# A change to a kernel

A Trainium2 kernel in raw Bass for eight cores. Each change is traced through the code before it is run; then its result is given, and at the end why.

## The inputs

From the reference program:

~~~python
D_MODEL = 1024
BATCH = 8
SEQ = 2048
DEPTH = 1
DEC_BATCH = 8
DEC_SEQ = 64
PAST_LEN = 4096
CHUNK = 64
Q_BLOCK = 128
H_A = 4
DK_A = 64
DV_A = 2 * DK_A
W_A = H_A * DV_A
H_B = 4
DK_B = 128
DV_B = 128
W_B = H_B * DV_B
QK_A = H_A * 2 * DK_A
QK_B = H_B * DK_B
W_IN = 2 * QK_A + 2 * W_A + 2 * QK_B + 2 * W_B + 2 * D_MODEL
EPS = 1e-6
def setup_inputs(seed: int = 0) -> dict:
    key = jax.random.key(seed)
    ks = jax.random.split(key, 20)
    f32 = jnp.float32
    nrm = lambda k, shape: jax.random.normal(k, shape, f32)
    return {
        "x_prompt": nrm(ks[0], (BATCH, SEQ, D_MODEL)),
        "x_sample": nrm(ks[1], (DEC_BATCH, DEC_SEQ, D_MODEL)),
        "cache_k_diff": nrm(ks[2], (DEPTH, DEC_BATCH, PAST_LEN, H_A, 2, DK_A)),
        "cache_v_diff": nrm(ks[3], (DEPTH, DEC_BATCH, PAST_LEN, H_A, DV_A)),
        "state_ret": nrm(ks[4], (DEPTH, DEC_BATCH, H_B, DK_B, DV_B)),
        "norm_g": 1.0 + 0.02 * nrm(ks[5], (DEPTH, D_MODEL)),
        "w_in": nrm(ks[6], (DEPTH, D_MODEL, W_IN)) * D_MODEL ** -0.5,
        "b_gate": 0.01 * nrm(ks[7], (DEPTH, 2, D_MODEL)),
        "qn_g": 1.0 + 0.02 * nrm(ks[8], (DEPTH, DK_A)),
        "kn_g": 1.0 + 0.02 * nrm(ks[9], (DEPTH, DK_A)),
        "lam_q1": 0.1 * nrm(ks[10], (DEPTH, DK_A)),
        "lam_k1": 0.1 * nrm(ks[11], (DEPTH, DK_A)),
        "lam_q2": 0.1 * nrm(ks[12], (DEPTH, DK_A)),
        "lam_k2": 0.1 * nrm(ks[13], (DEPTH, DK_A)),
        "subln_g": 1.0 + 0.02 * nrm(ks[14], (DEPTH, DV_A)),
        "w_o_diff": nrm(ks[15], (DEPTH, W_A, D_MODEL)) * W_A ** -0.5,
        "w_o_ret": nrm(ks[16], (DEPTH, W_B, D_MODEL)) * W_B ** -0.5,
        "w_out": nrm(ks[17], (DEPTH, D_MODEL, D_MODEL)) * D_MODEL ** -0.5,
    }
~~~

## The kernel

This version passes the check below. Parts that the changes do not touch are left out, as marked.

~~~python
import math
from contextlib import ExitStack
import numpy as np
import concourse.bass as bass
import concourse.mybir as mybir
from concourse.bass_utils import run_bass_kernel_spmd
F32 = mybir.dt.float32
BF = mybir.dt.bfloat16
AF = mybir.ActivationFunctionType
ALU = mybir.AluOpType
AX = mybir.AxisListType
D = 1024
SEQ = 2048
NS = 64
# ... lines 15 to 22 left out
class Signals:
# ... lines 24 to 35 left out
    def up(self, name, *key, by=1):
        sem = self.sem(name)
        self.value[name] += by
        assert key not in self.at_key, key
        self.at_key[key] = (name, self.value[name])
        return sem
    def at(self, *key):
        if self.counted is None:
            return self.sem("uncounted"), 1
        name, value = self.counted[key]
        return self.sem(name), value
def blk_info(b):
# ... lines 48 to 54 stand in the diff
BLOCKS_B = list(range(9, 17))
def bias_cols():
    p = np.arange(128, dtype=np.float64)
    cols, index = [], {}
    for h in range(4):
        for m in range(-2, 16):
            index[("pp", h, m)] = len(cols)
            cols.append(SLOPES[h] * (p - 128.0 * m - 192.0))
        for j in range(32):
            index[("sp", h, j)] = len(cols)
            cols.append(SLOPES[h] * (128.0 * j + p - (PAST + 32.0)))
        index[("sd", h)] = len(cols)
        cols.append(SLOPES[h] * (p - 32.0))
    return np.stack(cols, axis=1).astype(np.float32), index
def const_tables():
    p = np.arange(128)[:, None]
    q = np.arange(128)[None, :]
    same, later = (p // 64) == (q // 64), (p // 64) > (q // 64)
# ... lines 73 to 76 left out
    for h in range(4):
        T[:, h, :] = np.where(later, NEG, np.where(same & (p > q), 2.0 * SLOPES[h] * (q - p), 0.0))
        ahead = np.where(p > q, 2.0 * (p - q) - 128.0, -128.0)
        Dm[:, h, :] = np.where(later, 0.0, np.exp(ahead * LOGG[h]))
# ... lines 81 to 86 stand in the diff
        self.nbank = {"p": 0, "f": 0, "c": 0}
    def add(self, *step):
        self.steps.append(step)
    def bank(self, kind):
        n = self.nbank[kind]
        self.nbank[kind] += 1
        return 2 + n % 4 if kind == "p" else 6 + n % 2
    def projections(self):
# ... lines 95 to 98 left out
        for b in range(3):
            self.add("proj", b, "q", self.bank("p"))
        self.add("xtr", 3, 1)
        for b in range(3):
            self.add("proj", b, "k", self.bank("p"))
        self.add("norm", 4)
        self.add("xtr", 4, 0)
        for b in range(3):
            self.add("proj", b, "v", self.bank("p"))
            self.add("qktr", b)
        for b in range(3, 17):
            if b + 2 <= 16:
                self.add("norm", b + 2)
            self.add("proj", b, "q", self.bank("p"))
            if b > 3:
                self.add("qktr", b - 1)
            self.add("proj", b, "k", self.bank("p"))
            if b + 2 <= 16:
# ... lines 117 to 136 stand in the diff
            if b:
# ... lines 138 to 239 stand in the diff
def make_plan():
    plan = Plan()
    plan.projections()
    plan.middle()
    plan.output()
    return plan.steps
def build_program():
    steps = make_plan()
    counted = None
    for _ in range(2):
        nc = bass.Bass("TRN2", target_bir_lowering=False)
        with ExitStack() as stack:
            sig = Signals(nc, stack, counted)
            bias_tab = _write_program(nc, sig, steps)
        counted = sig.at_key
    return nc, bias_tab
def _write_program(nc, sig, steps):
    bias_tab_np, BI = bias_cols()
    NBC = bias_tab_np.shape[1]
    up, at = sig.up, sig.at
    def din(name, shape):
        return nc.dram_tensor(name, list(shape), F32, kind="ExternalInput").ap()
    def dout(name, shape):
        return nc.dram_tensor(name, list(shape), F32, kind="ExternalOutput").ap()
# ... lines 264 to 292 left out
    def rows(whole, own, b):
        return own if b == 0 else whole[(b - 1) * 128:b * 128, :]
# ... lines 295 to 299 left out
    KVQ = sb("KVQ", [128, 8192 + 16 * 520 + 8192], BF)
# ... lines 301 to 306 left out
    r32 = sb("r32", [128, 4, 128], F32)
# ... lines 308 to 336 left out
    V = KVQ[:, 8192:16512].rearrange("p (b h e) -> p b h e", b=16, h=4)
# ... lines 338 to 377 left out
    t2 = [ar2.take(384, F32) for _ in range(2)]
# ... lines 379 to 383 left out
    Rb = [ar2.take(512) for _ in range(2)]
# ... lines 385 to 394 left out
    u2 = [ar2.take(512, F32) for _ in range(2)]
    yb.append(ar2.take(512, F32))
    def unit_keys(u, j):
        first = TILES[u[1]][0]
# ... lines 399 to 401 left out
    def tensor_program(e):
        emptied = {}
        passed = {}
        def need(*key):
            sem, value = at(*key)
            if passed.get(sem.name, 0) < value:
                e.wait_ge(sem, value)
                passed[sem.name] = value
# ... lines 410 to 413 left out
        def mm_tm(bk, b, Wt):
            c0, nt = blk_info(b)
# ... lines 416 to 427 left out
        def proj(b, what, bk):
            c0, nt = blk_info(b)
# ... lines 430 to 452 left out
        def scores(step, pair, pt):
# ... lines 454 to 457 left out
            if u[0] == "p":
                h = u[2]
                c0, nq = unit_keys(u, j)
                first = TILES[u[1]][0]
# ... lines 462 to 492 left out
        def values(step, pt, last):
            u, j = step
            p = ptile[pt]
            started = j == Plan.unit_steps(u)[0]
            if started:
                take(4, "out_sum", u)
                take(5, "out_sum", u)
            need("exp", u, j)
            if u[0] == "p":
                h = u[2]
                c0, nq = unit_keys(u, j)
                need("V", j)
                for c in range(2):
                    for qi in range(c0 // 128, nq // 128):
                        ins = e.matmul(banks[4 + c][:, qi * 129:(qi + 1) * 129],
                                       lhsT=p[:, c * 384 + qi * 128:c * 384 + (qi + 1) * 128], rhs=V[:, j - 1, h, 0:129],
                                       start=(started and qi == 0), stop=(last and qi == nq // 128 - 1),
                                       skip_group_check=True)
            elif u[1] < 8:
                need("vc", u[1])
                need("vc_ones")
                for h in range(4):
                    ins = e.matmul(banks[4 + h // 2][:, (h % 2) * 129:(h % 2 + 1) * 129],
                                   lhsT=p[:, h * 128:(h + 1) * 128], rhs=vc[:, j, h, 0:129],
                                   start=(started and h % 2 == 0), stop=(last and h % 2 == 1), skip_group_check=True)
            else:
                need("V", 0)
                for h in range(4):
                    ins = e.matmul(banks[4 + h // 2][:, (h % 2) * 129:(h % 2 + 1) * 129],
                                   lhsT=p[0:NS, h * 128:(h + 1) * 128], rhs=V_s[0:NS, h, 0:129], start=(h % 2 == 0),
                                   stop=(h % 2 == 1), skip_group_check=True)
            ins.then_inc(up("values_mm", "pv_mm", u, j), 1)
        def ct(g, i, bk):
# ... lines 526 to 532 left out
            ins.then_inc(up("fill_mm", "ct", g, i), 1)
        def za(b, bk):
# ... lines 535 to 538 left out
        def rq(g, h, bk):
            c0, nq = (0, NS) if g == 0 else (NS + 256 * (g - 1), 256)
# ... lines 541 to 546 left out
        def rk(b, bk):
# ... lines 548 to 550 left out
        def rv(b, bk):
# ... lines 552 to 554 left out
        def rz(b, bk):
            take(bk, "szb", b)
            need("w", "rz", 0)
            mm_tm(bk, b, Wrz).then_inc(up("fill_mm", "rz_mm", b), 1)
        def rt(b, bk):
# ... lines 560 to 568 left out
        def rs(b, bk):
# ... lines 570 to 577 left out
        def ru(b, bk):
# ... lines 579 to 585 left out
        def ro(b, bk):
# ... lines 587 to 599 left out
        def out_tr(bk, b, out, own):
            c0, nt = blk_info(b)
            for h in range(4):
                gated = own[0:nt, h * 128:(h + 1) * 128] if b == 0 else out[:, h, c0:c0 + 128]
                ins = e.transpose(out=banks_bf[bk][:, h * 128:h * 128 + nt], in_=gated, identity=ident[0:nt, 0:nt])
            return ins
        def rb(b, bk):
            take(bk, "obT", b)
            need("gated_b", b)
            out_tr(bk, b, obT, gate_s[1]).then_inc(up("fill_mm", "rb_mm", b), 1)
        def oa(b, bk):
# ... lines 611 to 617 stand in the diff
            need("w", "gate", fb // 2)
            cols = slice((fb % 2) * 128, (fb % 2) * 128 + 128)
            for c in range(8):
                ins = e.matmul(banks[base][:, 0:n], lhsT=Wgate[fb // 2][:, c, cols], rhs=XNT[:, c, c0:c0 + n],
                               start=(c == 0), stop=(c == 7))
            ins.then_inc(up("gate_mm", "ga_mm", fb, t), 1)
            take(base + 1, "tgb", fb, t)
            cols = slice(256 + (fb % 2) * 128, 256 + (fb % 2) * 128 + 128)
            for c in range(8):
# ... lines 627 to 632 stand in the diff
                need("w", "oab", i, fb // 4)
                for b in range(17):
                    if fb == 0 and blk_info(b)[0] < c0 + n and sum(blk_info(b)) > c0:
                        need("oaT" if i == 0 else "obT", b)
                for c in range(4):
                    ins = e.matmul(banks[base + 2 + i][:, 0:n], lhsT=Wt[fb // 4][:, c, cols], rhs=src[:, c, c0:c0 + n],
                                   start=(c == 0), stop=(c == 3))
                ins.then_inc(up("gate_mm", what + "_mm", fb, t), 1)
        def out(b, pair):
            c0, nt = blk_info(b)
            need("mT", 7, 2 if b in BLOCKS_A else 4)
            for half in range(2):
                take(2 * pair + half, "y", b, half)
                need("w", "out", half)
                for c in range(8):
                    ins = e.matmul(banks[2 * pair + half][0:nt, :], lhsT=mT[:, c, c0:c0 + nt],
# ... lines 649 to 655 stand in the diff
            if kind in do:
                do[kind](*args)
    tanh_order = [(s[0], s[1]) for s in steps if s[0] in ("za", "rz")]
    silu_key = {"za": "sza", "rz": "szb"}
    tanh_before = {tanh_order[i]: (silu_key[tanh_order[i - 1][0]], tanh_order[i - 1][1]) for i in range(1, 34)}
    exp_back = {scores_in[i]: scores_in[i - 3] for i in range(3, len(scores_in))}
    gate_order = [(s[1], s[2]) for s in steps if s[0] == "gate"]
    gate_back = {gate_order[i]: gate_order[i - 2] for i in range(2, len(gate_order))}
    out_order = [s[1] for s in steps if s[0] == "out"]
    normed_order = ["sf" if s[0] == "sf" else s[1] for s in steps
                    if s[0] == "sf" or (s[0] == "finish" and s[1][0] == "p")]
    def slot(u):
        return normed_order.index(u) % 2
    def scalar_program(e):
        state = {"sq": 0, "gate": 0}
# ... lines 671 to 684 left out
        def proj(b, what, bk):
            nt = blk_info(b)[1]
            if what == "v":
                e.wait_ge(*at("v_mm", b))
                if b >= 2:
                    e.wait_ge(*at("v_out", b - 2))
                    e.wait_ge(*at("V", b - 2))
# ... lines 692 to 715 left out
        def scores(step, pair, pt):
            u, j = step
            p = ptile[pt]
            two = psall[:, pair * 1024:(pair + 1) * 1024].rearrange("p (c n) -> p c n", c=2)
            if step in exp_back:
                e.wait_ge(*at("pv_mm", *exp_back[step]))
            e.wait_ge(*at("s_mm", u, j))
            if u[0] == "p":
                c0, nq = unit_keys(u, j)
                col = BI[("pp", u[2], TILES[u[1]][0] - j)]
                ins = e.activation(out=p[:, 0:768].rearrange("p (c n) -> p c n", c=2)[:, :, c0:nq], in_=two[:, :, c0:nq],
                                   func=AF.Exp, bias=btab[:, col:col + 1], scale=1.0)
            elif u[1] < 8:
                for h in range(4):
                    col = BI[("sp", h, 4 * u[1] + j)]
                    ins = e.activation(out=p[:, h * 128:(h + 1) * 128].rearrange("p (c n) -> p c n", c=2),
                                       in_=two[:, :, h * 64:(h + 1) * 64], func=AF.Exp, bias=btab[:, col:col + 1], scale=1.0)
            else:
                for h in range(4):
                    col = BI[("sd", h)]
                    ins = e.activation(out=p[0:NS, h * 128:(h + 1) * 128].rearrange("p (c n) -> p c n", c=2),
                                       in_=two[0:NS, :, h * 64:(h + 1) * 64], func=AF.Exp, bias=btab[0:NS, col:col + 1],
                                       scale=1.0)
            ins.then_inc(up("exp", "exp", u, j), 1)
# ... lines 740 to 746 left out
        def za(b, bk):
            gate_tanh("za", "za_mm", b, bk)
        def rz(b, bk):
            gate_tanh("rz", "rz_mm", b, bk)
        def rq(g, h, bk):
# ... lines 752 to 756 left out
            elif h == 0:
                e.wait_ge(*at("ro_mm", 2 * g - 2))
            e.activation(out=qbT[:, h, 0:nq], in_=banks[bk][:, 0:nq], func=AF.Copy).then_inc(up("qbT", "qbT", g, h), 1)
        def rv(b, bk):
# ... lines 761 to 765 left out
        def ro(b, bk):
            nt = blk_info(b)[1]
            e.wait_ge(*at("ro_mm", b))
            if b:
                e.wait_ge(*at("gated_b", b - 1))
            e.activation(out=oc[0][0:nt, :], in_=banks[bk][0:nt, 0:384], func=AF.Copy)
            e.activation(out=oc[1][0:nt, :], in_=banks[bk][0:nt, 384:512], func=AF.Copy).then_inc(up("oc", "oc", b), 1)
        def oa(b, bk):
            c0, nt = blk_info(b)
            e.wait_ge(*at("oa_mm", b))
            e.mul(out=oaT[:, :, c0:c0 + nt], in_=banks_bf[bk][:, 0:512].rearrange("p (h t) -> p h t", h=4)[:, :, 0:nt],
                  mul=gsub[:, 0:1]).then_inc(up("oaT", "oaT", b), 1)
        def gate(fb, t, half):
            n = OUT_TILES[t][1]
            i = state["gate"] % 2
# ... lines 781 to 787 stand in the diff
            e.activation(out=tga[i][:, 0:n], in_=banks[4 * half][:, 0:n], func=AF.Tanh, bias=bgh[:, fb:fb + 1],
                         scale=0.5).then_inc(up("gate", "tga", fb, t), 1)
            e.wait_ge(*at("gb_mm", fb, t))
            if (fb, t) in gate_back:
                e.wait_ge(*at("u2", *gate_back[(fb, t)]))
            e.activation(out=tgb[i][:, 0:n], in_=banks[4 * half + 1][:, 0:n], func=AF.Tanh, bias=bgh[:, 8 + fb:9 + fb],
                         scale=0.5).then_inc(up("gate", "tgb", fb, t), 1)
        do = {"norm": norm, "proj": proj, "qktr": qktr, "scores": scores, "za": za, "rz": rz, "rq": rq, "rv": rv,
              "ro": ro, "oa": oa, "gate": gate}
        e.wait_ge(*at("ssx"))
        e.activation(out=rsx[:, 17:18], in_=epscol[:, 0:1], func=AF.Ln)
        for kind, *args in steps:
            if kind in do:
                do[kind](*args)
    def vector_program(e):
        state = {"sq": 0, "gate": 0, "out": 0, "junk": None}
        for b in range(17):
            e.memset(V[:, b - 1, :, 128:129] if b else V_s[:, :, 128:129], 1.0)
# ... lines 806 to 840 left out
        def xtr(b, bk):
            c0, nt = blk_info(b)
            e.wait_ge(*at("x_tr", b))
            e.tensor_copy(out=XNT[:, :, c0:c0 + nt], in_=banks_bf[bk].rearrange("p (k t) -> p k t", k=8)[:, :, 0:nt]
                          ).then_inc(up("XNT", "XNT", b), 1)
        def proj(b, what, bk):
# ... lines 847 to 881 left out
        def silu(b, bk, own, out, th):
            c0, nt = blk_info(b)
# ... lines 884 to 887 left out
            return e.scalar_tensor_tensor(out=out[:, :, c0:c0 + 128], in0=tanh.rearrange("p (h d) -> p h d", h=4),
                                          scalar=1.0, in1=banks[bk].rearrange("p (h d) -> p h d", h=4), op0=ALU.add,
                                          op1=ALU.mult)
        def za(b, bk):
            silu(b, bk, gate_s[0], oaT, ("za_th", b)).then_inc(up("silu", "sza", b), 1)
        def rz(b, bk):
            silu(b, bk, gate_s[1], obT, ("rz_th", b)).then_inc(up("silu", "szb", b), 1)
        def rk(b, bk):
# ... lines 896 to 901 stand in the diff
                e.wait_ge(*at("k_out", 16))
            else:
                e.wait_ge(*at("ru_mm", b - 1))
            e.tensor_tensor(out=khat[0:nt, :].rearrange("p (h d) -> p h d", h=4),
# ... lines 906 to 908 left out
        def rt(b, bk):
# ... lines 910 to 916 left out
        def rs(b, bk):
# ... lines 918 to 923 left out
                            op=ALU.mult).then_inc(up("sd", "sd", b), 1)
        def ru(b, bk):
            e.wait_ge(*at("ru_mm", b))
            if b == 0:
                e.wait_ge(*at("Rb", 0))
            elif b == 1:
                e.wait_ge(*at("r_s_out"))
            elif b > 2:
                e.wait_ge(*at("Rb", b))
            if b == 1:
                e.tensor_copy(out=r32[:].rearrange("p h e -> p (h e)"), in_=banks[bk]).then_inc(up("r32", "r32", b), 1)
                return
            for h in range(4):
                ins = e.scalar_tensor_tensor(out=r32[:, h, :], in0=r32[:, h, :], scalar=math.exp(128 * LOGG[h]),
# ... lines 938 to 945 left out
        def ro(b, bk):
# ... lines 947 to 957 left out
        def gated_b(b):
            c0, nt = blk_info(b)
            e.wait_ge(*at("brs", b))
            for h in range(4):
                gated = gate_s[1][0:nt, h * 128:(h + 1) * 128] if b == 0 else obT[:, h, c0:c0 + 128]
                ins = e.scalar_tensor_tensor(out=gated, in0=och[h][0:nt, :], scalar=brs[0:nt, h:h + 1], in1=gated,
                                             op0=ALU.mult, op1=ALU.mult)
            ins.then_inc(up("b_norm", "gated_b", b), 1)
        def rb(b, bk):
            c0, nt = blk_info(b)
            e.wait_ge(*at("rb_mm", b))
            e.tensor_copy(out=obT[:, :, c0:c0 + nt],
                          in_=banks_bf[bk][:, 0:512].rearrange("p (h t) -> p h t", h=4)[:, :, 0:nt]
                          ).then_inc(up("obT", "obT", b), 1)
        def ct(g, i, bk):
            e.wait_ge(*at("ct", g, i))
# ... lines 974 to 977 left out
        def squares(u, o, n, nt):
            i = slot(u)
            if state["junk"]:
                e.wait_ge(*at(*state["junk"]))
            state["junk"] = ("oss", u)
            for m in range(n):
                ins = e.scalar_tensor_tensor(out=junk[0:nt, m, :], in0=o(m), scalar=1.0, in1=o(m), op0=ALU.mult, op1=ALU.mult,
                                             accum_out=oss[0:nt, i, m:m + 1])
            ins.then_inc(up("a_norm", "oss", u), 1)
        def gated_a(u):
            i = slot(u)
            e.wait_ge(*at("ors", u))
            if u == "sf":
# ... lines 991 to 994 left out
            else:
                for m, b in enumerate(TILES[u[1]]):
                    c0 = blk_info(b)[0]
                    gated = oaT[:, u[2], c0:c0 + 128]
                    ins = e.scalar_tensor_tensor(out=gated, in0=t2[i][:, m * 128:(m + 1) * 128],
                                                 scalar=ors[:, i, m:m + 1], in1=gated, op0=ALU.mult, op1=ALU.mult)
            ins.then_inc(up("a_norm", "gated_a", u), 1)
        def finish(u):
            if u[0] == "s":
                return finish_cache(u)
            t, h = u[1], u[2]
            blks = TILES[t]
            n = len(blks)
            e.wait_ge(*at("pv_mm", u, blks[-1]))
            i = slot(u)
            if normed_order.index(u) >= 2:
                e.wait_ge(*at("gated_a", normed_order[normed_order.index(u) - 2]))
            both = psall[:, 2048:3072].rearrange("p (c x) -> p c x", c=2)[:, :, 0:n * 129].rearrange(
                "p c (n e) -> p c n e", e=129)
            e.reciprocal(out=zinv[:, :, 0:n], in_=both[:, :, :, 128]).then_inc(up("a_norm", "zinv", u), 1)
            e.wait_ge(*at("zinv", u))
            t3 = t2[i][:, 0:n * 128].rearrange("p (n e) -> p n e", e=128)
            e.scalar_tensor_tensor(out=t3, in0=both[:, 1, :, 0:128], scalar=neglam[:, 0:1],
                                   in1=zinv[:, 1, 0:n].unsqueeze(2).to_broadcast([128, n, 128]), op0=ALU.mult, op1=ALU.mult
                                   ).then_inc(up("a_norm", "t2", u), 1)
            e.wait_ge(*at("t2", u))
            for m in range(n):
# ... lines 1022 to 1029 stand in the diff
            two = psall[:, 2048:3072].rearrange("p (c x) -> p c x", c=2)[:, :, 0:258]
            total = osum.rearrange("p (c h) e -> p c (h e)", c=2)
            if g == 0:
                e.tensor_copy(out=total, in_=two).then_inc(up("a_norm", "out_sum", u), 1)
# ... lines 1034 to 1047 left out
        def sf():
# ... lines 1049 to 1053 left out
            e.wait_ge(*at("gated_a", normed_order[normed_order.index("sf") - 2]))
            squares("sf", lambda m: osum[0:NS, m, 0:128], 4, NS)
        def gate(fb, t, half):
            n = OUT_TILES[t][1]
            i = state["gate"] % 2
            state["gate"] += 1
            for m, (th, u, what) in enumerate(((tga, u1, "u1"), (tgb, u2, "u2"))):
                e.wait_ge(*at(("tga", "tgb")[m], fb, t))
                e.wait_ge(*at(what + "_mm", fb, t))
                if (fb, t) in gate_back:
                    e.wait_ge(*at("mT", *gate_back[(fb, t)]))
                e.scalar_tensor_tensor(out=u[i][:, 0:n], in0=th[i][:, 0:n], scalar=1.0,
                                       in1=banks[4 * half + 2 + m][:, 0:n], op0=ALU.add, op1=ALU.mult
                                       ).then_inc(up("u", what, fb, t), 1)
        def out(b, pair):
# ... lines 1069 to 1072 left out
            for half in range(2):
                cs = slice(half * 512, (half + 1) * 512)
                if n >= 2:
                    e.wait_ge(*at("y_out", out_order[n - 2], half))
                e.wait_ge(*at("y_mm", b, half))
                e.scalar_tensor_tensor(out=yb[(2 * n + half) % 4][0:nt, :], in0=banks[2 * pair + half][0:nt, :], scalar=0.5,
# ... lines 1079 to 1085 stand in the diff
                do[kind](*args)
    def pool_program(e):
        state = {"gate": 0}
        def load(key, dst, src):
            e.dma_start(out=dst, in_=src).then_inc(up("ld_" + "_".join(map(str, key)), *key, by=16), 16)
        def cols(c0, n=512):
            return w_in.rearrange("(kc p) n -> p kc n", p=128)[:, :, c0:c0 + n]
        def half_cols(w, i):
            return w.rearrange("(k p) n -> p k n", p=128)[:, :, i * 512:(i + 1) * 512]
        def load_cache(g):
# ... lines 1096 to 1098 left out
            for i in range(4):
                key = ("vc", g) if i == 3 else ("vc_part", g, i)
                e.dma_start(out=vc[:, i, :, 0:128], in_=src[:, i]).then_inc(up("ld_vc", *key, by=16), 16)
        load(("ident",), ident[:], c_ident)
        for i, (what, Wt) in enumerate((("q", Wq), ("k", Wk), ("v", Wv), ("z", Wz))):
            for half in range(2):
                load(("w", what, half), Wt[:, 4 * half:4 * half + 4, :], cols(512 * i)[:, 4 * half:4 * half + 4, :])
        load(("Ttab",), Ttab[:].rearrange("p h c -> p (h c)"), c_T)
        for i, (what, Wt) in enumerate((("rq", Wrq), ("rk", Wrk), ("rv", Wrv), ("rz", Wrz))):
            load(("w", what, 0), Wt, cols(2048 + 512 * i))
        def proj(b, what, bk):
# ... lines 1110 to 1112 left out
            elif what == "v":
# ... lines 1114 to 1127 left out
        def values_out(b, nt):
# ... lines 1129 to 1131 left out
            dst = V_s[0:nt, :, 0:128] if b == 0 else V[:, b - 1, :, 0:128]
            e.tensor_copy(out=dst, in_=vfb[b % 2][0:nt, :].rearrange("p (h e) -> p h e", h=4)).then_inc(up("V", "V", b), 1)
# ... lines 1134 to 1139 left out
        def inverse_root(x, y, t, what, u):
# ... lines 1141 to 1144 left out
            for i in range(3):
# ... lines 1146 to 1152 left out
                key = (what, u) if i == 2 else (what + "_y", u, i)
                e.tensor_tensor(out=y, in0=y, in1=t, op=ALU.mult).then_inc(up("newton", *key), 1)
                e.wait_ge(*at(*key))
        def row_scale_a(u, n, nt):
            i = slot(u)
            e.wait_ge(*at("oss", u))
            if normed_order.index(u) >= 2:
                e.wait_ge(*at("gated_a", normed_order[normed_order.index(u) - 2]))
            e.tensor_scalar(out=oss[0:nt, i, 0:n], in0=oss[0:nt, i, 0:n], scalar1=128 * EPS, scalar2=None, op0=ALU.add
# ... lines 1162 to 1170 stand in the diff
            nt = blk_info(b)[1]
            e.wait_ge(*at("bss", b))
            if b:
                e.wait_ge(*at("gated_b", b - 1))
# ... lines 1175 to 1181 left out
        def values(step, pt, last):
            u, j = step
            if last and u[0] == "s" and u[1] < 7:
                e.wait_ge(*at("ct", u[1], 1))
                e.wait_ge(*at("pv_mm", u, j))
                load_cache(u[1] + 1)
        def ru(b, bk):
# ... lines 1189 to 1192 left out
                e.tensor_copy(out=Rb[(b + 1) % 2], in_=r32[:].rearrange("p h e -> p (h e)")).then_inc(up("Rb", "Rb", b + 1), 1)
        def rk(b, bk):
            if b == 0:
                for last in (15, 16):
                    e.wait_ge(*at("v_out", last))
                    e.wait_ge(*at("k_out", last))
                e.wait_ge(*at("r_in"))
                e.tensor_copy(out=Rb[0], in_=r32[:].rearrange("p h e -> p (h e)")).then_inc(up("Rb", "Rb", 0), 1)
        def load_gate(p):
            e.dma_start(out=Wgate[p][:, :, 0:256], in_=cols(4096 + 256 * p, 256)
                        ).then_inc(up("ld_gate%d" % p, "w_half", "gate", p, by=16), 16)
            e.dma_start(out=Wgate[p][:, :, 256:512], in_=cols(5120 + 256 * p, 256)
                        ).then_inc(up("ld_gate%d" % p, "w", "gate", p, by=16), 16)
        def load_gates0():
            e.wait_ge(*at("za_mm", [s[1] for s in steps if s[0] == "za"][-1]))
            load_gate(0)
        def rz(b, bk):
# ... lines 1210 to 1216 left out
        def gate(fb, t, half):
            n = OUT_TILES[t][1]
            c0 = OUT_TILES[t][0]
            i = state["gate"] % 2
# ... lines 1221 to 1227 stand in the diff
                i = 0
            e.wait_ge(*at("u1", fb, t))
# ... lines 1230 to 1236 stand in the diff
                do[kind](*args)
    def sync_program(e):
        state = {"out": 0}
        def load_x(b):
            nt = blk_info(b)[1]
            e.dma_start(out=xin[b % 4][0:nt, :], in_=rows(x_p, x_s, b)).then_inc(up("xin%d" % (b % 4), "xin", b, by=16), 16)
        def load_res(n):
            b = out_order[n]
# ... lines 1245 to 1255 left out
        for i, (dst, src) in enumerate(consts):
            key = ("consts",) if i == len(consts) - 1 else ("const", i)
            e.dma_start(out=dst, in_=src).then_inc(up("consts", *key, by=16), 16)
        tables = [(Dtab[:].rearrange("p h c -> p (h c)"), c_D), (zeta, c_zeta), (epsx, c_epsx)]
        for i, (dst, src) in enumerate(tables):
            key = ("tables",) if i == len(tables) - 1 else ("table", i)
            e.dma_start(out=dst, in_=src).then_inc(up("tables", *key, by=16), 16)
# ... lines 1263 to 1267 left out
        def proj(b, what, bk):
# ... lines 1269 to 1273 left out
            elif what == "v":
# ... lines 1275 to 1277 left out
        def ru(b, bk):
# ... lines 1279 to 1281 left out
            elif b == 16:
                e.wait_ge(*at("r32", 16))
                e.dma_start(out=r_p.rearrange("h d e -> d h e"), in_=r32[:]).then_inc(up("r_p_out", "r_p_out", by=16), 16)
        def finish(u):
            if u == ("s", 8):
                e.wait_ge(*at("s_scaled"))
                e.wait_ge(*at("ct", 7, 1))
                e.dma_start(out=shifted[0:NS, :].rearrange("p (h e) -> p h e", h=4), in_=osum[NS:128, :, 0:128]
                            ).then_inc(up("s_shifted", "s_shifted", by=16), 16)
        def gate(fb, t, half):
            if (fb, t) == gate_order[0]:
                e.wait_ge(*at("pv_mm", *last_step))
                load_res(0)
                load_res(1)
        def out(b, pair):
# ... lines 1297 to 1299 left out
            for half in range(2):
                e.wait_ge(*at("y", b, half))
                e.dma_start(out=rows(y_p, y_s, b)[:, half * 512:(half + 1) * 512], in_=yb[(2 * n + half) % 4][0:nt, :]
                            ).then_inc(up("y_out%d" % ((2 * n + half) % 4), "y_out", b, half, by=16), 16)
            if n + 2 < 17:
                load_res(n + 2)
        do = {"norm": norm, "proj": proj, "ru": ru, "finish": finish, "gate": gate, "out": out}
        for kind, *args in steps:
            if kind in do:
                do[kind](*args)
# ... lines 1310 to 1315 stand in the diff
        e.wait_ge(*at("r_p_out"))
    if sig.counted is not None:
        for name in sorted({name for name, _ in sig.counted.values()}):
            sig.sem(name)
# ... lines 1320 to 1331 left out
def kernel(x_prompt, x_sample, cache_k_diff, cache_v_diff, state_ret, norm_g, w_in, b_gate, qn_g, kn_g,
# ... lines 1333 to 1354 left out
    for b in range(8):
# ... lines 1356 to 1361 left out
        in_maps.append(m)
# ... lines 1363 to 1375 left out
~~~

## The check

Each version is built for the chip and then run in the instruction-level simulator with its race detector on. The run must end, and the outputs must be finite and agree with the reference within bounds. A version can fail by a data race, a semaphore race, a deadlock, NaN or inf, wrong values, a read of memory that it has not written, or a refusal by the build. The simulator fills memory that was never written with NaN and refuses most reads of bytes that still belong to an earlier tile. The race detector takes semaphore waits and drains, with what follows from them, as order. Queue order serves between TensorE's matmuls and transposes, except in the row-tile case below; on another engine it does not order a compute instruction's write after an earlier compute instruction's read, whatever the distance. It also counts as data races, when nothing orders them, two engines on one PSUM bank and 32-partition quadrant, reads included; two matmuls from different row tiles of one tiling mode into one bank and quadrant; and two Pool instructions in which different Q7 cores both read or both write the same 16 partitions, the cores being counted from each operand's start partition. A wait on an engine's compute instruction covers its earlier compute instructions. Most reads of SBUF or PSUM bytes last written under another tensor's name are refused, padding included.

## Change 1, to the kernel above

~~~diff
--- before.py
+++ after.py
@@ -48,7 +48,6 @@
     if b == 0:
         return 0, NS
     return NS + (b - 1) * 128, 128
-ORDER = [0, 1, 2, 3, 4, 5]
 TILES = [[1], [2, 3, 4], [5, 6, 7], [8, 9, 10], [11, 12, 13], [14, 15, 16]]
 OUT_TILES = [(0, 363), (363, 363), (726, 362), (1088, 512), (1600, 512)]
 BLOCKS_A = list(range(0, 9))
@@ -81,6 +80,18 @@
         zeta[:, h] = KSC * np.exp((127 - np.arange(128)) * LOGG[h])
         epsx[:, h] = 4.0 * EPS * np.exp(-2.0 * (np.arange(128) + 1) * LOGG[h])
     return T, Dm, zeta, epsx
+def unit_order():
+    order, g = [], 0
+    for long, short in ((5, 0), (4, 1), (3, 2)):
+        for h in range(4):
+            order.append(("p", long, h))
+            if g < 9:
+                order.append(("s", g))
+                g += 1
+            order.append(("p", short, h))
+    return order
+ROOT_US = 7.5
+BOUNDARY_US = 2.4
 class Plan:
     def __init__(self):
         self.steps = []
@@ -117,20 +128,17 @@
                 self.add("xtr", b + 2, b % 2)
             self.add("proj", b, "v", self.bank("p"))
         self.add("qktr", 16)
+    PE_US = {"za": 1.95, "rk": 1.95, "rv": 1.95, "rz": 1.95, "rq": 0.98, "ro": 0.5, "ct": 0.5}
+    ACT_US = {"za": 0.65, "rz": 0.65, "rv": 0.65, "rq": 0.45, "ro": 0.7, "oa": 0.6}
     def fill(self, kind, *args):
         self.add(kind, *args, self.bank("f"))
+        cost = self.fill_cost((kind, *args))
+        self.pe += cost
+        self.act = max(self.act, self.pe) + self.ACT_US.get(kind, 0.0)
     def middle(self):
-        units = [("p", t, h) for t in ORDER for h in range(4)]
-        cost = {u: sum(self.step_cost(u, j) for j in self.unit_steps(u)) for u in units}
-        whole = sum(cost.values())
-        order, done, g = [], 0.0, 0
-        for u in units:
-            order.append(u)
-            done += cost[u]
-            while g < 9 and done >= whole * (g + 1) / 9.6:
-                order.append(("s", g))
-                g += 1
-        seq = [(u, j) for u in order for j in self.unit_steps(u)]
+        seq = [(u, j) for u in unit_order() for j in self.unit_steps(u)]
+        whole = sum(self.step_cost(u, j) for u, j in seq)
+        entered = {}
         base = []
         for b in range(17):
             base.append(("rk", b))
@@ -138,102 +146,185 @@
                 base.append(("ro", b - 1))
             if b == 0 or b % 2:
                 base += [("rq", 0 if b == 0 else (b + 1) // 2, h) for h in range(4)]
-            base += [("rv", b), ("rt", b)]
-            if b:
-                base.append(("rb", b - 1))
-            base += [("rz", b), ("rs", b), ("ru", b)]
-        base += [("ro", 16), ("rb", 16)]
-        first = [("za", b) for b in TILES[ORDER[1]] + [0]]
-        whole_fill = sum(self.fill_cost(f) for f in base) + sum(self.fill_cost(("za", b)) for b in range(17))
-        whole = sum(self.step_cost(u, j) for u, j in seq)
-        filled, stepped = 0.0, 0.0
-        gates_out = set()
-        later = []
-        def settle(ready):
-            for item in [x for x in later if ready(x)]:
-                self.add(*item[1])
-                later.remove(item)
+            base += [("rv", b), ("rt", b), ("rz", b), ("rs", b), ("ru", b)]
+        base += [("ro", 16)]
+        gates = []
+        passed = 0.0
+        for n, (u, j) in enumerate(seq):
+            if u[0] == "p" and u[1] not in entered:
+                entered[u[1]] = n
+                gates += [(passed / whole, b) for b in TILES[u[1]]]
+            passed += self.step_cost(u, j)
+        gates.append((0.55, 0))
+        gates.sort()
+        whole_fill = sum(self.fill_cost(f) for f in base) + 17 * self.PE_US["za"]
+        self.pe = self.act = 0.0
+        ready, later, floats, exp_done = {}, [], [], {}
+        done_a, order_a = set(), []
+        filled = stepped = 0.0
+        heads_left = {t: 4 for t in range(len(TILES))}
+        def now():
+            return self.pe
+        def emit(item):
+            kind, u = item
+            later[:] = [x for x in later if x[1] != item]
+            self.add(*item)
+            if kind == "squares":
+                later.append((now() + ROOT_US, ("gated_a", u)))
+            elif kind == "gated_a":
+                done_a.add(u)
+                if u == "sf":
+                    floats.append((now() + 2.0, ("oa", 0)))
+                else:
+                    heads_left[u[1]] -= 1
+                    if heads_left[u[1]] == 0:
+                        floats.extend((now() + 2.0, ("oa", b)) for b in TILES[u[1]])
+            else:
+                floats.append((now() + 2.0, ("rb", u)))
+        def settle():
+            for due, item in sorted(later, key=lambda x: x[0]):
+                if due <= now():
+                    emit(item)
+        def settle_a(keep):
+            for u in order_a[:len(order_a) - keep]:
+                for kind in ("squares", "gated_a"):
+                    if any(x[1] == (kind, u) for x in later):
+                        emit((kind, u))
+        def settle_b(b):
+            if any(x[1] == ("gated_b", b) for x in later):
+                emit(("gated_b", b))
         def put(f):
             nonlocal filled
-            if f[0] in ("rb", "ro"):
-                settle(lambda x: x[1][0] == "gated_b")
-            elif f[0] == "oa":
-                settle(lambda x: x[1][0] == "gated_a" and (f[1] == 0) == (x[1][1] == "sf"))
-            if f[0] == "sf":
+            kind, b = f[0], f[1]
+            if kind == "sf":
+                settle_a(1)
                 self.add("sf")
-                later.append((n + 2, ("gated_a", "sf")))
+                order_a.append("sf")
+                later.append((now() + ROOT_US, ("gated_a", "sf")))
+                return
+            if kind == "ro":
+                if b:
+                    settle_b(b - 1)
+            self.fill(*f)
+            if kind in ("rk", "rt", "rs", "rv", "ru"):
+                ready[f] = now() + (3.5 if kind == "ru" else 1.7)
+            if kind == "ro":
+                later.append((now() + 2.0 + ROOT_US, ("gated_b", b)))
+            if kind == "za" and not gates:
+                self.add("load_gates0")
+            if kind not in ("oa", "rb"):
+                filled += self.fill_cost(f)
+        def after(f):
+            kind, b = f[0], f[1]
+            first = {"rt": [("rk", b)], "rs": [("rt", b)], "ru": [("rv", b)], "ro": [("rs", b), ("ru", b - 1)]}
+            return max([ready.get(x, 0.0) for x in first.get(kind, [])] + [0.0])
+        def next_gate():
+            b = gates.pop(0)[1]
+            put(("za", b))
+        def put_next():
+            settle()
+            share = stepped / whole
+            due = [x for x in floats if x[0] <= now()]
+            if due:
+                floats.remove(due[0])
+                put(due[0][1])
+            elif gates and gates[0][0] <= share + 0.04:
+                next_gate()
+            elif base and after(base[0]) <= now():
+                put(base.pop(0))
+            elif gates:
+                next_gate()
+            elif base:
+                put(base.pop(0))
             else:
-                self.fill(*f)
-            if f[0] == "ro":
-                later.append((n + 2, ("gated_b", f[1])))
-            filled += self.fill_cost(f)
-            if f[0] == "za":
-                gates_out.add(f[1])
-                if len(gates_out) == 17:
-                    self.add("load_gates0")
-        n = 0
-        for b in TILES[ORDER[0]]:
+                return False
+            return True
+        def scores(n):
+            u, j = seq[n]
+            self.add("scores", seq[n], n % 2, n % 3)
+            pe, act = self.step_parts(u, j)
+            self.pe += pe
+            self.act = max(self.act, self.pe + 0.2) + act
+            exp_done[n] = self.act + 0.2
+        for b in TILES[seq[0][0][1]]:
+            gates.remove((0.0, b))
             put(("za", b))
-        self.add("scores", seq[0], 0, 0)
+        scores(0)
         for n, (u, j) in enumerate(seq):
-            for ahead in (2, 3):
+            for ahead, i in ((3, 0), (2, 1)):
                 if n + ahead < len(seq):
                     u2, j2 = seq[n + ahead]
-                    if u2[0] == "s" and u2[1] < 8 and j2 == 0 and ahead == 3:
-                        self.fill("ct", u2[1], 0)
-                    if u2[0] == "s" and u2[1] < 8 and j2 == 0 and ahead == 2:
-                        self.fill("ct", u2[1], 1)
+                    if u2[0] == "s" and u2[1] < 8 and j2 == 0:
+                        self.fill("ct", u2[1], i)
             if n + 1 < len(seq):
-                self.add("scores", seq[n + 1], (n + 1) % 2, (n + 1) % 3)
+                scores(n + 1)
+            steps = self.unit_steps(u)
+            begun = now()
+            new = j == steps[0] and n > 0
+            while (filled < whole_fill * stepped / whole or (new and now() < begun + BOUNDARY_US)) and put_next():
+                pass
             stepped += self.step_cost(u, j)
-            settle(lambda x: x[0] <= n)
-            while filled < whole_fill * stepped / whole and (first or base):
-                put(first.pop(0) if first else base.pop(0))
-            last = j == self.unit_steps(u)[-1]
+            settle()
+            last = j == steps[-1]
             if last and u[0] == "p":
                 for b in TILES[u[1]]:
-                    if b not in gates_out:
-                        first.remove(("za", b))
+                    if any(x[1] == b for x in gates):
+                        gates[:] = [x for x in gates if x[1] != b]
                         put(("za", b))
+            self.pe = max(self.pe, exp_done[n])
             self.add("values", (u, j), n % 3, last)
+            self.pe += self.step_parts(u, j)[0]
             if last:
+                if u[0] == "p":
+                    settle_a(1)
+                    order_a.append(u)
                 self.add("finish", u)
                 if u[0] == "p":
-                    settle(lambda x: x[1][0] == "gated_a" and x[1][1] != "sf")
-                    later.append((n + 2, ("gated_a", u)))
-                if u == ("s", 8):
-                    first += [("sf",), ("oa", 0)]
-                if u[0] == "p" and u[2] == 0 and u[1] != ORDER[-1]:
-                    first += [("za", b) for b in TILES[ORDER[ORDER.index(u[1]) + 1]] if b not in gates_out and ("za", b) not in first]
-                if u[0] == "p" and u[2] == 3:
-                    first += [("oa", b) for b in TILES[u[1]]]
-        n += 9
-        settle(lambda x: True)
-        for f in first + base:
-            put(f)
-        settle(lambda x: True)
+                    later.append((now() + 2.5, ("squares", u)))
+                elif u[1] == 8:
+                    floats.append((now() + 6.0, ("sf", 0)))
+        first_gates = [(self.gate_order()[i], i) for i in range(2)]
+        while base or floats or later or gates:
+            settle()
+            if not put_next():
+                if first_gates:
+                    (fb, t), i = first_gates.pop(0)
+                    self.add("gate_in", fb, t, i)
+                    self.pe += 3.5
+                elif later:
+                    emit(min(later, key=lambda x: x[0])[1])
+                else:
+                    put(floats.pop(0)[1])
     @staticmethod
     def unit_steps(u):
         if u[0] == "s":
             return [0] if u[1] == 8 else [0, 1, 2, 3]
         return list(range(1, TILES[u[1]][-1] + 1))
     @staticmethod
+    def step_parts(u, j):
+        if u[0] == "s":
+            return 0.26, 1.3
+        n = len(TILES[u[1]]) - max(0, j - TILES[u[1]][0])
+        return 0.13 * n, 0.26 + 0.214 * n
+    @staticmethod
     def step_cost(u, j):
-        if u[0] == "s":
-            return 1.5
-        return 0.2 + 0.0018 * (len(TILES[u[1]]) * 128 - max(0, j - TILES[u[1]][0]) * 128)
+        return max(2 * Plan.step_parts(u, j)[0], Plan.step_parts(u, j)[1])
     @staticmethod
     def fill_cost(f):
-        whole = {"za": 1.73, "rk": 1.73, "rv": 1.73, "rz": 1.73, "rq": 0.87, "ro": 0.5}
-        cost = whole.get(f[0], 0.25)
-        return cost / 2 if f[0] == "rq" and f[1] == 0 else cost
+        cost = Plan.PE_US.get(f[0], 0.27)
+        return cost / 4 if f[0] == "rq" and f[1] == 0 else cost
+    PASSES = (((3, 4), BLOCKS_B), ((0, 1, 2), BLOCKS_A))
+    def gate_order(self):
+        return [(fb, t) for tiles, _ in self.PASSES for fb in range(8) for t in tiles]
     def output(self):
+        order = self.gate_order()
         n = 0
-        for tiles, blocks in (((0, 1, 2), BLOCKS_A), ((3, 4), BLOCKS_B)):
-            for fb in range(8):
-                for t in tiles:
-                    self.add("gate", fb, t, n % 2)
-                    n += 1
+        for tiles, blocks in self.PASSES:
+            for _ in range(8 * len(tiles)):
+                self.add("gate", *order[n], n % 2)
+                n += 1
+                if n + 1 < len(order):
+                    self.add("gate_in", *order[n + 1], (n + 1) % 2)
             for b in blocks:
                 self.add("out", b, self.nbank["c"] % 4)
                 self.nbank["c"] += 1
@@ -611,7 +702,7 @@
             take(bk, "oaT", b)
             need("gated_a", "sf" if b == 0 else ("p", (b + 1) // 3, 3))
             out_tr(bk, b, oaT, gate_s[0]).then_inc(up("fill_mm", "oa_mm", b), 1)
-        def gate(fb, t, half):
+        def gate_in(fb, t, half):
             c0, n = OUT_TILES[t]
             base = 4 * half
             take(base, "tga", fb, t)
@@ -627,6 +718,9 @@
                 ins = e.matmul(banks[base + 1][:, 0:n], lhsT=Wgate[fb // 2][:, c, cols], rhs=XNT[:, c, c0:c0 + n],
                                start=(c == 0), stop=(c == 7))
             ins.then_inc(up("gate_mm", "gb_mm", fb, t), 1)
+        def gate(fb, t, half):
+            c0, n = OUT_TILES[t]
+            base = 4 * half
             cols = slice((fb % 4) * 128, (fb % 4) * 128 + 128)
             for i, (what, Wt, src) in enumerate((("u1", Woa, oaT), ("u2", Wob, obT))):
                 take(base + 2 + i, what, fb, t)
@@ -649,7 +743,7 @@
                                    rhs=Wout[:, c, half * 512:(half + 1) * 512], start=(c == 0), stop=(c == 7))
                 ins.then_inc(up("y_mm", "y_mm", b, half), 1)
         do = {"xtr": xtr, "proj": proj, "qktr": qktr, "scores": scores, "values": values, "ct": ct, "za": za, "rq": rq,
-              "rk": rk, "rv": rv, "rz": rz, "rt": rt, "rs": rs, "ru": ru, "ro": ro, "rb": rb, "oa": oa, "gate": gate,
+              "rk": rk, "rv": rv, "rz": rz, "rt": rt, "rs": rs, "ru": ru, "ro": ro, "rb": rb, "oa": oa, "gate_in": gate_in, "gate": gate,
               "out": out}
         e.wait_ge(*at("ident"))
         for kind, *args in steps:
@@ -781,7 +875,7 @@
             state["gate"] += 1
             if state["gate"] == 1:
                 e.wait_ge(*at("obT", 16))
-                e.wait_ge(*at("gated_a", ("p", ORDER[-1], 3)))
+                e.wait_ge(*at("gated_a", normed_order[-1]))
             e.wait_ge(*at("ga_mm", fb, t))
             if (fb, t) in gate_back:
                 e.wait_ge(*at("u1", *gate_back[(fb, t)]))
@@ -896,6 +990,7 @@
             nt = blk_info(b)[1]
             e.wait_ge(*at("rk_mm", b))
             if b == 0:
+                e.wait_ge(*at("V", 16))
                 e.wait_ge(*at("v_out", 15))
                 e.wait_ge(*at("v_out", 16))
                 e.wait_ge(*at("k_out", 15))
@@ -1022,8 +1117,10 @@
                 ins = e.scalar_tensor_tensor(out=t3[:, m, :], in0=both[:, 0, m, 0:128], scalar=zinv[:, 0, m:m + 1],
                                              in1=t3[:, m, :], op0=ALU.mult, op1=ALU.add)
             ins.then_inc(up("a_norm", "out_sum", u), 1)
+        def squares_of(u):
+            i, n = slot(u), len(TILES[u[1]])
             e.wait_ge(*at("out_sum", u))
-            squares(u, lambda m: t3[:, m, :], n, 128)
+            squares(u, lambda m: t2[i][:, m * 128:(m + 1) * 128], n, 128)
         def finish_cache(u):
             g = u[1]
             e.wait_ge(*at("pv_mm", u, Plan.unit_steps(u)[-1]))
@@ -1079,7 +1176,7 @@
                                        in1=xres[n % 2][0:nt, cs], op0=ALU.mult, op1=ALU.add
                                        ).then_inc(up("y", "y", b, half), 1)
         do = {"norm": norm, "xtr": xtr, "proj": proj, "qktr": qktr, "za": za, "rz": rz, "rk": rk, "rt": rt, "rs": rs,
-              "ru": ru, "ro": ro, "rb": rb, "ct": ct, "finish": finish, "sf": sf, "gated_a": gated_a,
+              "ru": ru, "ro": ro, "rb": rb, "ct": ct, "finish": finish, "squares": squares_of, "sf": sf, "gated_a": gated_a,
               "gated_b": gated_b, "gate": gate, "out": out}
         for kind, *args in steps:
             if kind in do:
@@ -1162,9 +1259,8 @@
                             ).then_inc(up("newton", "oss_eps", u), 1)
             e.wait_ge(*at("oss_eps", u))
             inverse_root(oss[0:nt, i, 0:n], ors[0:nt, i, 0:n], nwt[0:nt, 0, 0:n], "ors", u)
-        def finish(u):
-            if u[0] == "p":
-                row_scale_a(u, len(TILES[u[1]]), 128)
+        def squares(u):
+            row_scale_a(u, len(TILES[u[1]]), 128)
         def sf():
             row_scale_a("sf", 4, NS)
         def ro(b, bk):
@@ -1221,7 +1317,7 @@
             state["gate"] += 1
             if state["gate"] == 1:
                 e.wait_ge(*at("ro_mm", 16))
-                e.wait_ge(*at("gated_a", ("p", ORDER[-1], 3)))
+                e.wait_ge(*at("gated_a", normed_order[-1]))
                 e.wait_ge(*at("obT", 16))
                 for i in range(2):
                     load(("w", "out", i), Wout[:, :, i * 512:(i + 1) * 512], half_cols(w_out, i))
@@ -1230,7 +1326,7 @@
             e.wait_ge(*at("u2", fb, t))
             e.tensor_tensor(out=mT[:, fb, c0:c0 + n], in0=u1[i][:, 0:n], in1=u2[i][:, 0:n], op=ALU.add
                             ).then_inc(up("mT", "mT", fb, t), 1)
-        do = {"proj": proj, "values": values, "rk": rk, "ru": ru, "finish": finish, "sf": sf, "ro": ro, "load_gates0": load_gates0,
+        do = {"proj": proj, "values": values, "rk": rk, "ru": ru, "squares": squares, "sf": sf, "ro": ro, "load_gates0": load_gates0,
               "rz": rz, "gate": gate}
         for kind, *args in steps:
             if kind in do:
@@ -1310,6 +1406,7 @@
         for b in (15, 16):
             e.wait_ge(*at("v_out", b))
             e.wait_ge(*at("k_out", b))
+        for b in out_order[-2:]:
             for half in range(2):
                 e.wait_ge(*at("y_out", b, half))
         e.wait_ge(*at("r_s_out"))
~~~

### Trace

1. Hunks in order.
 - `ORDER` goes; `unit_order()` pairs tiles 5/0, 4/1, 3/2 per head, with an `s` unit between.
 - `middle` gets a time model. `squares` becomes its own step, `oa`/`rb` float, and the end loop emits two `gate_in` steps.
 - `output` runs tiles (3,4) and blocks 9..16 first, with `gate_in` two gates ahead.
 - PE `gate` splits: `gate_in` writes banks base and base+1, `gate` writes base+2 and base+3.
 - The first-gate waits of scalar and pool use `normed_order[-1]`.
 - Vector `rk(0)` waits `V` 16.
 - Vector `finish` loses the `out_sum` wait and the squares; `squares_of` takes them over.
 - Pool's row scale moves to `squares`.
 - Sync's final waits use `out_order[-2:]`.

2. Unit order. Heads 0..3 of (5,0) carry s0..s3, heads of (4,1) carry s4..s7, and `("p",3,0)` is followed by s8. All 24 p units and 9 s units appear; the last is `("p",2,3)`. Is `ct` in time? s0 starts at n=16, so `ct` 0 comes at step 13, `ct` 1 at step 14 and its scores at step 15. s1 comes after a one-step p0 and a 16-step p5, so `load_cache(1)`, which waits for s0's last `pv_mm`, is issued before PE reaches `ct(1,0)`. The bias index for tile 5, j=1 is 14-1=13, inside -2..15.

3. `za` supply. The first unit enters at share 0.0, so `gates.remove((0.0, b))` finds blocks 14..16. Every tile's gates are forced before its first `finish`, since the loop under `last and u[0] == "p"` runs before `values`. Block 0 is entered at 0.55, while s8 lies near 165/212 = 0.78; each unit boundary calls `put_next`, so it is out before `gated_a("sf")`. Each way of issuing shrinks `gates` before `put`, so `load_gates0` is emitted exactly once, at the last `za`.

4. Slots of `t2`, `oss` and `ors`. At `finish` number k, `settle_a(1)` emits squares and `gated_a` for 0..k-2. Vector then waits `gated_a` of `normed_order[k-2]`, which stands earlier on its own queue. `put(("sf",0))` settles the same way before `sf`. Pool's `row_scale_a(k)` waits `oss` k, from vector in the same step, and `gated_a` k-2, from an earlier step. No cycle arises. `t2[i]` holds 384 fp32, which fits `m < 3`.

5. The removed wait: `e.wait_ge(*at("out_sum", u))` used to follow the last reads of `zinv` inside `finish`. Can the next p unit's `e.reciprocal(out=zinv...)` now overwrite `zinv` before those reads end, since vector queue order does not order a write after a read? That `finish` starts with a wait for its own `pv_mm`. The first `values` of the following unit does `take(4, "out_sum", u)`. The body of `take` is left out, but its keys name the event that empties the bank, and each new tenant needs the former's. So `pv_mm` of unit k follows `out_sum` of unit k-1 through PE, also across an s unit. That orders the write.

6. `squares_of` itself: it waits `out_sum`, reads `t2[i]` under the same slot, and `junk` is guarded by `state["junk"]`. Squares of a p unit may land after those of `sf`; the chain follows emission order and the two slots differ. `nwt` is shared by row scales on pool, but `inverse_root` waits on its last key before it returns.

7. `gated_b` and `rb`. `put(("ro", b))` first calls `settle_b(b-1)`, so the scalar wait for `gated_b` b-1 points backwards. `rb(b)` is floated only once `gated_b` is emitted. `rz(b)` precedes `ro(b)` in `base`, so `szb` exists before `gated_b`; the wait on `brs` follows vector's `bss`, which follows `szb`. The `rb` order is rising, so `obT` 16 is still the last `obT`.

8. `oa`. `heads_left` reaches 0 after four `gated_a`. PE needs head 3's event. Head 2's lies before it, since at least one other p finish comes between and `settle_a(1)` forces order. Therefore all heads are covered.

9. Are both early `gate_in` steps always emitted? If not, `at("ga_mm", ...)` would miss a key and the build would stop. `gate_in` is issued only when `put_next` returns False. After the last finish, squares are due at +2.5 and `gated_a` 7.5 later. If `ro(16)` is last, its `gated_b` is due 9.5 later. The floats cost 0.27 each and only a few remain, so they cannot fill 9.5 or 10; the two `gate_in` steps add 3.5 each and are used first. Both appear.

10. Their banks. The first uses banks 0 and 1 (last tenant: exp of the scores), the second 4 and 5 (last tenant: `out_sum`). Later fills use only banks 6 and 7. `Wgate[0]` is covered by `need("w", "gate", 0)`; `load_gates0` waits only for a `za_mm` earlier on PE.

11. Steady output: gate 0, `gate_in` 2, gate 1, `gate_in` 3. `gate_in` 2 takes bank 0 behind `tga` 0, issued by scalar in the preceding gate. Good through 15.

12. The pass boundary. `gate_in` 16 and 17 have filled banks 0, 1, 4 and 5 before the first eight `out` steps, and `out(9, 0)` takes bank 0 behind `tga` 16, whose step stands after the outs. Deadlock? Scalar's table has no `out`. Its gate 16 needs `ga_mm` and `gb_mm` 16 (issued), `u1` and `u2` of gate 14 (before the outs on vector); gate 17 needs those of gate 15. So scalar empties all four banks while PE waits, and `out` goes on. Vector reads `tga` 16 later, and gate 18 waits for `u1` 16 before reusing the slot. No cycle.

13. `mT`: blocks 9..16 cover columns 1088..2111, exactly tiles 3 and 4; `need("mT", 7, 4)` is pool's last of that pass. Tiles 0..2 end with (7,2). `out_order` ends 7, 8; the sync waits on the last two blocks cover all four `yb` slots, and block 0's `nt` stays 64.

14. First-gate arenas. `normed_order[-1]` is `("p",2,3)`, since `sf` is floated soon after s8. Its `gated_a` is last by due time. With `obT` 16 this covers PE's and vector's earlier work. An `oa` after `rb(16)` touches `oaT`, not the `ar2` tiles seen here.

15. `rk(0)`. It falls near step 8, when PE has needed only early `V` blocks; the `V` 16 wait orders `khat` behind pool's reads. Later fills pass bank 6 behind `rk`'s reader. The first `rq(0,0)` uses the other bank; its scalar waits are left out, as are pool `rz` lines and the query waits in `scores`.

16. Forecast: no printed line fails. The riskiest new access is the `zinv` rewrite without the local `out_sum` wait, closed by `take(4, "out_sum", u)` ahead of `pv_mm`; the next is the early occupation of banks 0, 1, 4, 5 across the outs, closed because scalar runs on without `out`. The remaining doubt is a race over aliased memory in left-out lines.

Verdict before the run: it passes the check (chance of passing: 72 in 100).

### Result

The version failed with a data race.

~~~text
RaceCondition: Single-core race (core 0)
WRITE(r32) without proper synchronization with prior op READ(r32) which is Pool instruction #126, but this WRITE is only synchronized with Pool instructions through #125.
Prior Instruction I-10229 :  PL TensorCopy out=[dt.bfloat16@TMP_set+7424:[[9216, 128], [1, 512]]] in=[dt.float32@r32_set:[[512, 128], [1, 512]]]  update:S[Rb]++1
Current Instruction I-8621 : DVE TensorScalarPtr out=[dt.float32@r32_set:[[512, 128], [1, 128]]] in=[dt.float32@r32_set:[[512, 128], [1, 128]], 0.01718302357081791, dt.float32@psall_set+3072:[[4096, 128], [1, 128]]] op0=AluOpType.mult reverse0=False op1=AluOpType.add reverse1=False apply_transpose=False is_tensor_scalar_addr=False is_scalar_tensor_tensor=True is_tensor_tensor_scan=False negate_second_output=False 
~~~

## Trying a fix

The message sets a DVE write of `r32` against Pool instruction #126, the copy of `r32` into an `Rb` buffer; DVE has waited for Pool only through #125. In vector `ru`, block 0 waits `Rb` 0, block 1 writes with `tensor_copy`, and blocks above 2 wait `Rb` b. The `TensorScalarPtr` of block 2 alone has no wait for the copy that Pool's `ru(1)` signals as `Rb` 2. PE needs no such copy for `ru_mm` 2, since `ro(2)` follows `ru(2)`. Formerly `("rb", 1)` stood before `("ru", 2)` and settled `gated_b` 1, whose `brs` wait likely follows the copy on Pool. The change takes `rb` out of `base` and lets `gated_b` come later. A repair must order `Rb` 2 before block 2's write. Waiting in vector `ru` does so for every schedule; pinning `rb` would undo the floating.

~~~diff
--- before.py
+++ after.py
@@ -1024,5 +1024,5 @@
             elif b == 1:
                 e.wait_ge(*at("r_s_out"))
-            elif b > 2:
+            elif b > 1:
                 e.wait_ge(*at("Rb", b))
             if b == 1:
~~~

Block 2 now waits for the copy of block 1's state before its first write of `r32`, as later blocks do. The copy belongs to Pool's earlier `ru(1)` step and needs only earlier work, likely `r32` 1 and `ro_mm` 0, so no cycle should arise. No count or space changes. The remaining risk is another order that the old schedule implied, in left-out lines or in memory reused by the gates, which this first race hid. Chance of passing: 70 in 100.

The patched version passed the check.

The run confirms the cure: the missing wait on `Rb` 2 was the only fault the check still found; the patched version was not run on a chip. It adds one wait and keeps the floating `rb` and `gated_b`. It forbids the overlap of block 2's update with that copy, which was the race itself. That `brs` and `ro_mm` 0 are involved was guessed from left-out lines.

## Why change 1 failed

The rule that decides is the check's: waits give order, and a wait on an engine's compute instruction covers its earlier compute instructions. Vector's `gated_b(1)`, settled ahead of `ru(2)`, carried such a wait and protected the update before the change. Now it is due 9.5 after `ro(1)` or forced at `ro(2)`.

A chip is exposed too: the Trainium skill's architecture overview calls unsynchronised concurrent access a real hazard. A late Pool copy would take a partly updated state into `Rb`.

The trace in hindsight. Step 7 fell short, though what it states holds. It checked that "`settle_b(b-1)`, so the scalar wait for `gated_b` b-1 points backwards" and that `rb` order rises. It never asked what Vector's earlier `gated_b(1)`, with its wait on `brs`, had been ordering. No step visited Vector's `ru`.

The removed `base.append(("rb", b - 1))` showed that the covering wait could move. That Pool signals `brs` is an inference from Pool's `ro` waiting on `bss`.

Step 15 names the wrong bank: the three `za` fills of blocks 14..16 draw banks 6, 7 and 6, so by the printed `bank` `rk(0)` takes 7 and `rq(0,0)` takes 6; its argument holds with the two exchanged.

Step 16's choice of `zinv` as the riskiest access was not the place that failed. Its forecast that no printed line fails was false. Its remaining doubt, aliased memory in left-out lines, pointed away from `r32`, whose unguarded write is in printed lines; the patched version passed with `zinv` as the change left it.

To carry over. When a step carrying a cross-engine wait is moved later in an issue order, list the accesses it used to precede on that engine, and check that each is still ordered after the other engine's conflicting access, by a wait of its own or by an earlier one that covers it, special first iterations included.
